# A change to a kernel

A Trainium2 kernel in raw Bass. Each change is traced through the code before it is run; then its result is given, and at the end why.

## The inputs

From the reference program:

~~~python
D_MODEL = 1024
BATCH = 1
SEQ = 256
DEPTH = 2
N_A_LAYERS = DEPTH // 2
N_B_LAYERS = DEPTH - N_A_LAYERS
CHUNK = 128
A_EXPAND = 2
A_WIDTH = A_EXPAND * D_MODEL
A_GROUPS = 16
A_GROUP_DIM = A_WIDTH // A_GROUPS
HEAD_DIM = 64
N_Q_HEADS = D_MODEL // HEAD_DIM
N_KV_HEADS = max(1, N_Q_HEADS // 8)
Q_PER_KV = N_Q_HEADS // N_KV_HEADS
B_WIDTH = N_Q_HEADS * HEAD_DIM
KV_WIDTH = N_KV_HEADS * HEAD_DIM
WINDOW = 128
ROPE_THETA = 10000.0
EPS = 1e-5
N_MIXERS = 2
N_RET_LAYERS = (DEPTH + 1) // 2
N_MLA_LAYERS = DEPTH // 2
DN_ALPHA = (2.0 * DEPTH) ** 0.25
DN_BETA = (8.0 * DEPTH) ** -0.25
LN_EPS = 1e-5
ROPE_BASE = 10000.0
RET_HEADS = 4
RET_DK = D_MODEL // RET_HEADS
RET_DV = 2 * RET_DK
RET_HK = RET_HEADS * RET_DK
RET_HV = RET_HEADS * RET_DV
RET_IN = 2 * RET_HK + 2 * RET_HV
RET_CHUNK = 128
MLA_HEADS = 8
MLA_NOPE = 128
MLA_ROPE = 64
MLA_VDIM = 128
MLA_Q_RANK = 384
MLA_KV_RANK = 256
MLA_IN = MLA_Q_RANK + MLA_KV_RANK + MLA_ROPE
MLA_QBLOCK = 128
PEER_HEADS = 8
def setup_inputs(seed=0):
    out = dict(first_inputs(seed))
    for name, value in second_inputs(seed + 1).items():
        if name != "x":
            out[name + "_2"] = value
    return out
def setup_inputs(seed=0):
    import zlib
    import numpy as np
    out = dict(_drawn_inputs(seed))
    spreads = {}
    factors = {'a_norm_g': 5.345,
     'a_ln_g': 8.0,
     'a_ln_b': 8.0,
     'a_bs': 8.0,
     'kv_norm_g': 8.0,
     'b_kv': 4.573,
     'b_norm_g': 8.0,
     'b_bq': 8.0,
     'b_sinks': 3.894,
     'ret_gn_g_2': 8.0,
     'ret_gn_b_2': 8.0,
     'mla_q_norm_2': 8.0,
     'mla_kv_norm_2': 8.0,
     'peer_u_2': 2.94}
    for name, (base, spread) in spreads.items():
        noise = np.random.default_rng([zlib.crc32(name.encode()), seed]).standard_normal(out[name].shape)
        drawn = base * np.exp(spread * noise) if base else spread * noise
        out[name] = __import__('jax').numpy.asarray(drawn.astype(out[name].dtype))
    for name, factor in factors.items():
        out[name] = (out[name] * factor).astype(out[name].dtype)
    return out
~~~

## The kernel

This version passes the check below. Parts that the changes do not touch are left out, as marked.

~~~python
from contextlib import ExitStack
import numpy as np
import concourse.bass as bass
from concourse import mybir
P = 128
T = 256
NB = T // P
D = 1024
DC = D // P
W_A = 2048
RING = 2
SPLIT = 4
GATED = 23
SPAN = 39
MERGED = 3
# ... lines 16 to 20 left out
HEADS_B, KVH, DH = 16, 2, 64
RET_H, RET_DK, RET_DV = 4, 256, 512
MLA_H, Q_RANK, KV_RANK, ROPE = 8, 384, 256, 64
# ... lines 24 to 64 left out
def first_index(stages):
    at, out = 0, {}
# ... lines 67 to 70 left out
SLAB0, N_SLABS = first_index(SLAB_STAGES)
X0, _ = first_index(X_STAGES)
SLABS = dict(SLAB_STAGES)
XTILES = dict(X_STAGES)
# ... lines 75 to 84 left out
def tiles_before(slab):
    return sum(1 for name, count in SLAB_STAGES for n in range(count)
               if gives_tile(name, n) and SLAB0[name] + n < slab and (SLAB0[name] + n) % 4 == slab % 4)
# ... lines 88 to 94 left out
def build(nc, h_kept, slabs, x_in, cols_in, rows_in, ws_in, keys_in, pos_row, pos_col, rope_in, diff_in, out):
    f32, u32, i32 = mybir.dt.float32, mybir.dt.uint32, mybir.dt.int32
    f32r = mybir.dt.float32r
    ALU, ACT, AX = mybir.AluOpType, mybir.ActivationFunctionType, mybir.AxisListType
    ctx = ExitStack()
    with ctx:
        def sb(name, shape, dt=f32):
            return ctx.enter_context(nc.sbuf_tensor(name, shape, dt))
        made = {}
        def sem(name):
            if name not in made:
                made[name] = ctx.enter_context(nc.semaphore(name))
            return made[name]
# ... lines 108 to 129 left out
        st = sb("st", [P, 8, 6])
        mv = sb("mv", [P, 8, 2])
        rstd = sb("rstd", [P, 8])
        mx = sb("mx", [P, 32])
        negm = sb("negm", [P, 32])
        rsum = sb("rsum", [P, 32])
        esink = sb("esink", [P, 32])
        idle = sb("idle", [P, 1])
        rden = sb("rden", [P, 32])
        GG = [ctx.enter_context(nc.psum_tensor(f"GG{i}", [P, 2, 512], f32)) for i in range(2)]
        G = [GG[i // 2][:, i % 2, :] for i in range(4)]
        XX = [ctx.enter_context(nc.psum_tensor(f"XX{i}", [P, 2, 512], f32)) for i in range(2)]
        X = [XX[i // 2][:, i % 2, :] for i in range(4)]
# ... lines 143 to 154 left out
        def bc(ap, axis, n):
            shape = list(ap.shape)
# ... lines 157 to 176 left out
        B_sink = area(32000, 16)
# ... lines 178 to 183 left out
        B_qT = area(5888, DC, T)
# ... lines 185 to 213 left out
        M_c = area(0, NB, 768)
# ... lines 215 to 219 left out
        M_qn = area(4864, MLA_H, T)
        M_qr = area(6912, NB, 512)
        M_qrT = area(7936, 4, T)
# ... lines 223 to 226 left out
        M_oTh = area_r("M_oTh", 21248, DC, T)
# ... lines 228 to 253 left out
        QUERIES = SLABS["pq0"] - MERGED
# ... lines 255 to 265 left out
        half_done = sem("half_done")
        g_free = [sem(f"g_free{i}") for i in range(4)]
        x_full = sem("x_full")
        x_free = [sem(f"x_free{i}") for i in range(4)]
        dve_step, act_step, pool_step = sem("dve_step"), sem("act_step"), sem("pool_step")
# ... lines 271 to 279 left out
        def at(n, size):
            return bass.ds(n * size, size) if not isinstance(n, int) else slice(n * size, (n + 1) * size)
        def flat(ap):
            names = "abcd"[:len(ap.shape) - 1]
            return ap.rearrange(f"p {' '.join(names)} -> p ({' '.join(names)})")
# ... lines 285 to 288 left out
        def x_read(eng, stage, i=None):
            tiles = range(max(0, XTILES[stage] - 4), XTILES[stage]) if i is None else [i]
# ... lines 291 to 293 left out
        def g_tile(eng, stage, j, n):
            s = SLAB0[stage] + j
            eng.wait_ge(half_done, n * 2 + 2 * (SLAB0[stage] + 1))
            return G[s % 4], g_free[s % 4]
        def w_tile(eng, stage, g, b):
# ... lines 299 to 301 left out
            else:
                eng.wait_ge(half_done, 2 * (SLAB0[stage] + WIDE[stage] * (g + 1)))
            return G[s % 4], g_free[s % 4]
        def g_read(eng, stage):
            for n in range(max(0, SLABS[stage] - 4), SLABS[stage]):
                if gives_tile(stage, n):
                    s = SLAB0[stage] + n
                    eng.wait_ge(g_free[s % 4], tiles_before(s) + 1)
# ... lines 310 to 337 left out
        def _(pe):
# ... lines 339 to 349 left out
            def bank_free(s, r):
                before = tiles_before(s)
                if before or not isinstance(r, int) or r:
                    pe.wait_ge(g_free[s % 4], r + before)
# ... lines 354 to 368 left out
            def project_wide(stage, src, ready=None, first=0, needed=lambda p, half: 2 * p + half + 1, following=None):
# ... lines 370 to 374 left out
                for g in range(first, groups):
# ... lines 376 to 378 left out
                    for p in range(per - 2 if tail else per):
                        for half in range(2):
                            inputs_ready(g, p, half)
                            wide_half(stage, g, p, half, src, range(NB)).then_inc(half_done, 1)
                    if tail:
# ... lines 384 to 388 left out
                        for p, half in ((per - 2, 0), (per - 2, 1), (per - 1, 0)):
                            wide_half(stage, g, p, half, src, [1]).then_inc(half_done, 1)
                        wide_half(stage, g, per - 1, 1, src, [1], [0])
                        following()
                        wide_half(stage, g, per - 1, 1, src, [1], [1]).then_inc(half_done, 1)
            def lead_part(s, out, b, chunks, src, rounded, rest, first, final, between=None, transposed=None):
# ... lines 395 to 407 left out
                def rest_of_activations(half):
# ... lines 409 to 413 left out
                    if b == 1:
                        last.then_inc(half_done, 1)
# ... lines 416 to 447 left out
            def project_slab(s, r, src, k, rows, between=None):
                hi, lo = src
                bank_free(s, r)
                bank = G[s % 4]
                for half in range(2):
# ... lines 453 to 464 left out
                    last.then_inc(half_done, 1)
# ... lines 466 to 473 left out
            def project_merged(l, m):
                s0, pair = SLAB0[f"pq{l}"] + MERGED, m % 2
                s = s0 + m
                if m < 2:
                    for i in range(2):
                        pe.wait_ge(g_free[2 * pair + i], tiles_before(s0 + 2 * pair + i))
                else:
                    pe.wait_ge(*pair_taken(l, m))
                for half in range(2):
                    q = half_ready(s, 0, half)
                    parts = [(4 * half + i, a, slice(i * 256 + a * P, i * 256 + (a + 1) * P)) for i in range(4) for a in range(2)]
# ... lines 485 to 490 left out
                    last.then_inc(half_done, 1)
# ... lines 492 to 530 left out
            def release_used():
                for stage, i in used:
                    pe.wait_ge(x_full, X0[stage] + i + 1)
                    pe.sem_inc(half_done, 1)
                used.clear()
            def attention(name, scores, transposes, values, between=None):
                for kind, k in attention_order(name):
                    stage = f"{name}_{kind}{k}"
                    if kind == "t":
                        if between is not None:
                            between(k, 0)
                        pe.wait_ge(sem(f"p_{name}"), k + 1)
                    if kind == "v":
                        for u in VALUES_OF[name][k]:
                            x_read(pe, f"{name}_t{u}")
                    if kind == "k":
                        if k % 2 == 0:
                            half_ready(SLAB0["m_kv1"], 0, k // 2)
                        keys_values(4 + k, x_begin(stage, 0))
                        if k % 2:
                            half_used(stage, 0)
                        continue
                    if (kind, name) == ("s", "m") and k in (4, 6):
                        x_read(pe, f"m_k{k - 4}")
                    if (kind, name) == ("v", "m") and k >= 2:
                        x_read(pe, f"m_k{2 * k - 3}")
                    tile = x_begin(stage, 0)
                    if kind == "s":
                        last = scores(k, tile)
                    elif kind == "v":
                        last = values(k, tile)
                    else:
                        for to, src in transposes(k):
                            last = nc.tensor.transpose(tile[:, to:to + P], src, ident[:, :])
                    last.then_inc(x_full, 1)
                    if kind == "t":
                        release_used()
                        if between is not None:
                            between(k, 1)
# ... lines 570 to 604 left out
            def gate_chunk(n):
# ... lines 606 to 614 left out
                if c % 4 == 3:
                    last.then_inc(half_done, 1)
# ... lines 617 to 627 left out
            transpose_rows("b_qtr", B_q, tiles=(0, 1, 2))
            gate_chunk(0)
            gate_chunk(1)
            transpose_rows("b_qtr", B_q, tiles=(3,))
# ... lines 632 to 653 left out
            def b_values(k, tile):
                b, i = k // 2, k % 2
                for a in range(4):
                    parts = [(2 * (4 * i + a) + e, kc) for e in range(2) for kc in range(b + 1)]
# ... lines 658 to 698 left out
            def experts(l):
                lead_rows(f"pq{l}", hT, lambda i: transpose_block(f"p_tr{l}", h, f"h_mix{l}", 1, [i]), f"rounded_p_tr{l}",
                          lambda i: x_read(pe, f"p_tr{l}", i))
                def scores(i):
                    b, part = SCORES[i]
                    if part == 1:
                        s = SLAB0[f"pq{l}"] + 2
                        pe.wait_ge(g_free[s % 4], tiles_before(s) + 1)
# ... lines 707 to 745 left out
                def gates(x):
# ... lines 747 to 750 left out
                    for q in range(4):
                        to = X[gate_bank(l, x % 2)][:, q * P:(q + 1) * P]
# ... lines 753 to 770 left out
                def v_slab(j, r, first):
                    for a in range(2):
# ... lines 773 to 776 left out
                        last.then_inc(half_done, 1)
# ... lines 778 to 791 left out
                for d in range(2):
                    for j, a in ((2, 0), (2, 1), (3, 0), (3, 1)):
# ... lines 794 to 796 left out
                        elif d:
                            last.then_inc(half_done, 1)
                pe.wait_ge(x_full, y0 + 4)
                pe.sem_inc(half_done, 1)
# ... lines 801 to 902 left out
            def out_half(p, half, parts=(0, 1)):
# ... lines 904 to 910 left out
                if 1 in parts:
                    last.then_inc(half_done, 1)
# ... lines 913 to 921 left out
        def _(act):
            def row(dst, name, loaded="rows_loaded", a=0, n=None):
                n = ROWN[name] if n is None else n
                src = rows_in[0:1, ROW0[name] + a:ROW0[name] + a + n]
                act.dma_start(dst, src.broadcast_to([P, n])).then_inc(sem(loaded), 16)
# ... lines 927 to 935 left out
            def split_half(s, half, r=0):
                j = s % 2
                act.wait_ge(slab_loaded[j][half], r * 32 + 16 * (s // 2 + 1))
                n = 2 * s + half - SPLIT
                if n >= 0:
                    act.wait_ge(half_done, r * 8 + (n + 1))
                n = columns_of(s)
                nc.scalar.activation(w_hi[:, 2 * j + half, 0:n], ring[j][:, half * 1024:half * 1024 + n],
                                     ACT.Copy).then_inc(hi_ready, 1)
            def split(s, r=0):
                for half in range(2):
                    split_half(s, half, r)
# ... lines 948 to 985 left out
            def seam(stage, name, following, first=None):
# ... lines 987 to 996 left out
                if following:
                    split_half(s0, 1)
                    split_half(s0 + 1, 0)
                if first is not None:
                    first()
                if following:
                    split_half(s0 + 1, 1)
                root_block(name, 1)
            def round_T(stage, to, scale=None, tiles=4):
                for i in range(tiles):
                    tile, _ = x_tile(act, stage, i)
                    for dst, g in zip(to, scale or [None]):
                        if g is None:
                            last = nc.scalar.activation(flat(dst[:, 2 * i:2 * i + 2, :]), tile[:, :], ACT.Copy)
                            continue
                        for a in range(min(2, dst.shape[1] - 2 * i)):
# ... lines 1013 to 1022 stand in the diff
                        tile, free = g_tile(act, stage, (first + j) % 4, n)
                        nc.scalar.activation(flat(dst)[:, at(n, 512)], tile[:, :], func).then_inc(free, 1)
            def take_wide(stage, dst, blocks, then={}, done=None):
                def take(g, b):
                    tile, free = w_tile(act, stage, g, b)
                    nc.scalar.activation(dst[:, b, g * 512:(g + 1) * 512], tile[:, :], ACT.Copy
                                         ).then_inc(sem(done) if done else free, 1)
                for j in range(SLABS[stage]):
# ... lines 1031 to 1034 left out
                    if SLAB0[stage] + j + RING < N_SLABS:
                        split(SLAB0[stage] + j + RING)
                    if j in then:
                        then[j]()
                if 1 in blocks:
                    take(SLABS[stage] // 2 - 1, 1)
            def take_rows(stage, dst, every=1):
                for j, n in slabs_of(stage):
                    if j % every == 0:
# ... lines 1044 to 1050 stand in the diff
                        s, row = units[name][k]
                        act.wait_ge(sem(f"max_{name}"), k + 1)
                        n = s.shape[1]
                        if sinks:
                            nc.scalar.activation(esink[:, row:row + n], esink[:, row:row + n], ACT.Exp)
                        tile, free = x_tile(act, stage, 0)
# ... lines 1057 to 1063 stand in the diff
                        tile, free = x_tile(act, stage, 0)
                        nc.scalar.activation(probsT[name][k], tile[:, :], ACT.Copy).then_inc(free, 1)
                    elif kind == "v" and round_to is not None:
                        tile, _ = x_tile(act, stage, 0)
                        nc.scalar.activation(flat(round_to[:, 2 * k:2 * k + 2, :]), tile[:, :], ACT.Copy
                                             ).then_inc(sem(f"rounded_{name}"), 1)
                    if (kind, k) in then:
                        then[kind, k]()
            root_block("a", 0)
            split_half(0, 0)
# ... lines 1074 to 1076 left out
            split_half(0, 1)
            act.wait_ge(sem("a_scale"), 1)
            for g in range(2):
                nc.scalar.activation(xs[:, 1, g * 512:(g + 1) * 512], h[:, 1, g * 512:(g + 1) * 512], ACT.Copy,
                                     scale=rstd[:, 1:2]).then_inc(sem("xs_a"), 1)
# ... lines 1082 to 1098 left out
            def mix_weights():
                act.dma_start(flat(A_ws), ws_in).then_inc(sem("ws_loaded"), 16)
# ... lines 1101 to 1117 left out
            for i in range(8):
                s = SLAB0["a_g"] + i
                act.wait_ge(half_done, 2 * (s + 1))
                nc.scalar.activation(G[s % 4][:, :], G[s % 4][:, :], ACT.Silu).then_inc(sem("a_silu"), 1)
# ... lines 1122 to 1127 left out
            def keep_residual(b, g):
                s = wide_slab("a_out", g, b)
                act.wait_ge(sem("xs_b"), 2 * b + g + 1)
                nc.scalar.activation(h[:, b, g * 512:(g + 1) * 512], G[s % 4][:, :], ACT.Copy).then_inc(g_free[s % 4], 1)
# ... lines 1132 to 1139 left out
            split_half(SLAB0["b_q"] + RING, 0)
            round_tile("b_tr", hKV_hi, 0, "kv_g", "rounded_kv", "b_rest")
            split_half(SLAB0["b_q"] + RING, 1)
            round_tile("b_tr", hKV_hi, 1, "kv_g", "rounded_kv", "b_rest")
            split_half(SLAB0["b_q"] + 1 + RING, 0)
            round_tile("b_tr", hKV_hi, 2, "kv_g", "rounded_kv", "b_rest")
            split_half(SLAB0["b_q"] + 1 + RING, 1)
# ... lines 1147 to 1149 left out
            take_cols("b_g", B_gT, ACT.Silu, count=1)
            tile, free = x_tile(act, "b_ktr", 0)
            act.wait_ge(sem("pads_zero"), 2)
            nc.scalar.activation(flat(B_kTe)[0:64, :], tile[0:64, :], ACT.Copy)
# ... lines 1154 to 1160 stand in the diff
                    nc.scalar.activation(flat(B_gT)[:, j * 512:(j + 1) * 512], tile[:, :], ACT.Silu).then_inc(free, 1)
# ... lines 1162 to 1168 stand in the diff
                ("t", 9): last_gates})
            seam("b_out", "fin", "r_v", lambda: round_block("r_tr", hT_hi, 0))
            round_block("r_tr", hT_hi, 1)
            take_wide("r_v", R_vh, (0, 1), done="rounded_r_v")
# ... lines 1173 to 1179 left out
            for i in range(RET_H):
                act.wait_ge(sem("r_s_scaled"), i + 1)
                nc.scalar.activation(flat(R_sh[:, i, :, :]), X[(X0["r_s"] + i) % 4][:, :], ACT.Copy
                                     ).then_inc(sem("rounded_r_s"), 1)
            for i in range(8):
                tile, free = x_tile(act, "r_y", i)
                nc.scalar.activation(R_y[:, i % 2, (i // 2) * RET_DV:(i // 2 + 1) * RET_DV], tile[:, :],
                                     ACT.Copy).then_inc(free, 1)
# ... lines 1188 to 1197 left out
            def experts(l):
                round_block(f"p_tr{l}", hT_hi, 1)
                act.wait_ge(sem(f"h_mix{l}"), 2 * NB)
                act.dma_start(flat(keysT), keys_in[l]).then_inc(sem(f"keys_loaded{l}"), 16)
# ... lines 1202 to 1204 left out
                def take_query_columns():
                    for i in range(2):
                        tile, free = x_tile(act, f"p_qt{l}", i)
                        nc.scalar.activation(flat(K_q[:, 2 * i:2 * i + 2, :]), tile[:, :], ACT.Copy).then_inc(free, 1)
# ... lines 1209 to 1214 left out
                def copy_part(m):
                    act.wait_ge(half_done, 2 * (SLAB0[f"pq{l}"] + MERGED + m + 1))
                    if m:
                        act.wait_ge(sem(f"summed{l}"), m)
                    nc.scalar.activation(addend[:, :, :], parts_of(m)[1], ACT.Copy).then_inc(sem(f"part_copied{l}"), 1)
                for n in range(8):
# ... lines 1221 to 1232 left out
                    else:
                        nc.scalar.activation(flat(K_q)[:, at(n, 512)], tile[:, :], ACT.Copy).then_inc(free, 1)
# ... lines 1235 to 1269 left out
                def hot1(x):
# ... lines 1271 to 1274 left out
                    for q in range(4):
                        last = nc.scalar.activation(hot[:, x % 3, q, :], iota[:, :], ACT.Abs,
                                                    bias=picksT[:, 0, 4 * x + q:4 * x + q + 1], scale=-1.0)
                    last.then_inc(sem(f"distance{l}"), 1)
                    act.wait_ge(sem(f"distance{l}"), hot1_count(x))
                    nc.scalar.activation(hot[:, x % 3, :, :], hot[:, x % 3, :, :], ACT.Relu, bias=1.0,
                                         scale=-1.0).then_inc(sem(f"hot1_{l}"), 1)
# ... lines 1282 to 1300 left out
                for n in range(GATED + SPAN, 64):
                    if n == 63:
                        act.wait_ge(half_done, 2 * SLAB0[f"v{l}"] - 1)
                        x_read(act, f"p_w{l}")
                        for j in range(4):
                            nc.scalar.activation(hT_hi[:, j, :], big[:, at(j, T)], ACT.Copy).then_inc(sem(f"gated_hi{l}"), 1)
# ... lines 1307 to 1322 left out
            def round_latents(stage, i, chunks):
                tile, _ = x_tile(act, stage, i)
                for a, c in enumerate(chunks):
                    last = nc.scalar.activation(M_cTh[:, c, :], tile[:, a * T:(a + 1) * T], ACT.Copy, scale=col("m_kvg", c))
                last.then_inc(sem(f"rounded_{stage}"), 1)
            def latent_norm(name, r, a, z):
# ... lines 1329 to 1331 left out
                for b in range(NB):
                    nc.scalar.activation(M_cn[:, b, a:z], M_c[:, b, a:z], ACT.Copy, scale=rstd[:, r + b:r + b + 1]
                                         ).then_inc(sem(f"{name}_ready"), 1)
            def take_keys_values(stage, i, n):
                tile, free = x_tile(act, stage, i)
                if n % 2 == 0:
                    nc.scalar.activation(flat(M_kn[:, n:n + 2, :]), tile[:, :], ACT.Copy).then_inc(free, 1)
# ... lines 1339 to 1346 stand in the diff
                nc.scalar.activation(M_c[:, :, at(n, 256)], tile[:, :].rearrange("p (b n) -> p b n", b=NB),
                                     ACT.Copy).then_inc(free, 1)
                if n == 1:
                    latent_norm("cnk", 0, 0, KV_RANK)
                if n:
                    split(SLAB0["m_in"] + n + RING)
                if n == 1:
                    round_latents("m_ck", 0, (0, 1))
# ... lines 1355 to 1364 stand in the diff
            tile, free = x_tile(act, "m_krt", 0)
            act.wait_ge(sem("pads_zero"), 5)
            nc.scalar.activation(M_krTe[0:64, :], tile[0:64, 0:T], ACT.Copy)
# ... lines 1368 to 1381 stand in the diff
            seam("m_out", "mix1", "pq1", lambda: round_block("p_tr1", hT_hi, 0))
            experts(1)
        @block.vector
        def _(dve):
            taken = [0]
            def link(ins):
                taken[0] += 1
                ins.then_inc(dve_step, 1)
                dve.wait_ge(dve_step, taken[0])
            V = nc.vector
            def stats(name, rows, centered, gathered=None, middle=None):
                k = 0
                parts = []
                for r in rows:
                    n = r.shape[1]
# ... lines 1397 to 1407 left out
                if centered:
                    V.tensor_scalar(rstd[:, 0:n], mv[:, 0:n, 1], EPS, None, ALU.add).then_inc(sem(f"var_{name}"), 1)
                else:
                    link(V.tensor_tensor(rstd[:, 0:n], mv[:, 0:n, 0], mv[:, 0:n, 0], ALU.mult))
                    V.scalar_tensor_tensor(rstd[:, 0:n], rstd[:, 0:n], EPS, mv[:, 0:n, 1], ALU.add,
                                           ALU.add).then_inc(sem(f"var_{name}"), 1)
# ... lines 1414 to 1417 left out
            def variance(name, b, centered):
                link(V.bn_aggr(mv[:, b, :], st[:, 2 * b:2 * b + 2, :].rearrange("p a b -> p (a b)")))
                mean, var, r = mv[:, b, 0:1], mv[:, b, 1:2], rstd[:, b:b + 1]
                if centered:
                    V.tensor_scalar(r, var, EPS, None, ALU.add).then_inc(sem(f"var_{name}"), 1)
                else:
                    link(V.tensor_scalar(r, mean, mean, EPS, ALU.mult, ALU.add))
                    V.tensor_scalar(r, r, var, None, ALU.add).then_inc(sem(f"var_{name}"), 1)
# ... lines 1426 to 1430 left out
            def norm_block(name, tiles, w, b, between=None):
# ... lines 1432 to 1439 left out
                for g, (tile, free) in enumerate(tiles):
                    V.scalar_tensor_tensor(half_row(h, b, g), tile, rstd[:, b:b + 1], w[:, 1, g * 512:(g + 1) * 512],
                                           ALU.mult, ALU.add).then_inc(sem(f"h_{name}"), 1)
# ... lines 1443 to 1447 left out
            def rest_tile(stage, hi, lo, n, g=None, rounded=None, done=None):
# ... lines 1449 to 1455 left out
                else:
                    for c in range(4):
                        last = V.scalar_tensor_tensor(lo[:, 4 * i + c, b * P:(b + 1) * P], tile[:, c * P:(c + 1) * P],
                                                      col(g, 4 * i + c), hi[:, 4 * i + c, b * P:(b + 1) * P],
                                                      ALU.mult, ALU.subtract)
                last.then_inc(sem(done) if done else free, 1)
            def rest_T(stage, to, scale=None, tiles=4):
                for i in range(tiles):
                    tile, free = x_tile(dve, stage, i)
                    dve.wait_ge(sem(f"rounded_{stage}"), i + 1)
                    for (hi, lo), g in zip(to, scale or [None]):
                        if g is None:
                            last = V.tensor_tensor(flat(lo[:, 2 * i:2 * i + 2, :]), tile[:, :],
                                                   flat(hi[:, 2 * i:2 * i + 2, :]), ALU.subtract)
                            continue
                        for a in range(min(2, lo.shape[1] - 2 * i)):
                            last = V.scalar_tensor_tensor(lo[:, 2 * i + a, :], tile[:, a * T:(a + 1) * T],
                                                          col(g, 2 * i + a), hi[:, 2 * i + a, :], ALU.mult, ALU.subtract)
                    last.then_inc(free, 1)
# ... lines 1475 to 1484 stand in the diff
                     for q in range(4)]
                x1, x2 = x[:, :, :, 0:32], x[:, :, :, 32:64]
                cos, sin = bc(table[:, :, 0, :], 2, n), bc(table[:, :, 1, :], 2, n)
# ... lines 1488 to 1491 left out
                V.tensor_tensor(x1, t[0], t[1], ALU.subtract)
                V.tensor_tensor(x2, t[2], t[3], ALU.add).then_inc(done, 1)
            def rotate_bank(x, n, table, tmp, outs, done):
                nb = x.shape[1]
# ... lines 1496 to 1503 left out
                for y in outs:
                    V.tensor_tensor(y[:, :, :, 0:32], x1, t[0], ALU.subtract)
                    last = V.tensor_tensor(y[:, :, :, 32:64], x2, t[1], ALU.add)
                last.then_inc(done, 1)
            def rest_half(s, half):
# ... lines 1509 to 1525 stand in the diff
                    m = slice(row, row + s.shape[1])
                    x_read(dve, f"{name}_s{k}")
                    if sinks:
                        link(V.tensor_tensor(rsum[:, m], rsum[:, m], esink[:, m], ALU.add))
                    link(V.reciprocal(rden[:, m], rsum[:, m]))
                    for u in range(s.shape[1]):
                        last = V.tensor_scalar(s[:, u, :], s[:, u, :], rden[:, row + u:row + u + 1], None, ALU.mult)
                    last.then_inc(sem(f"p_{name}"), 1)
                maximum(0)
                maximum(1)
                for k in range(UNITS[name]):
                    normalize(k)
                    for i in taken_ahead[k] if k in taken_ahead else []:
                        take_values(i)
                    if k + 2 < UNITS[name]:
                        maximum(k + 2)
                    if k in then:
                        then[k]()
                    for i in taken_at[k] if k in taken_at else []:
                        take_values(i)
# ... lines 1546 to 1583 left out
            def decay_rates():
                dve.wait_ge(sem("decay_exp"), 1)
                V.tensor_scalar(R_lg[:, 1, :], R_lg[:, 0, :], -1.0, 1.0, ALU.mult, ALU.add).then_inc(sem("one_minus"), 1)
# ... lines 1587 to 1607 left out
            for b in range(NB):
                parts = [slice(q * 1024, (q + 1) * 1024) for q in range(2)]
# ... lines 1610 to 1629 left out
            for i in range(8):
# ... lines 1631 to 1633 left out
                V.tensor_tensor(G[s % 4][:, :], G[s % 4][:, :], flat(A_y[:, two, :]), ALU.mult).then_inc(sem("a_times"), 1)
# ... lines 1635 to 1638 left out
                dve.sem_inc(g_free[s % 4], 1)
# ... lines 1640 to 1650 left out
            tiles = [first[0], add_part("a_out", 1.0, 1, 0)]
# ... lines 1652 to 1654 left out
            tiles = [first[1], add_part("a_out", 1.0, 1, 1)]
# ... lines 1656 to 1664 left out
            for i in range(4):
# ... lines 1666 to 1668 left out
                link(V.tensor_tensor(tile[:, :], tile[:, :], B_bq[:, g * 512:(g + 1) * 512], ALU.add))
# ... lines 1670 to 1675 left out
            link(V.tensor_tensor(kv, kv, bc(B_bkv, 1, NB), ALU.add))
            rotate_bank(kv[:, :, 0:P].rearrange("p b (g d) -> p b g d", g=KVH), KVH, B_rope, TMP,
                        [B_kdup[:, :, :, a, :] for a in range(2)], sem("k_rotated"))
            dve.wait_ge(sem("pads_zero"), 3)
            V.tensor_copy(B_vz[:, :, :, 64:128], kv[:, :, P:2 * P].rearrange("p b (g d) -> p b g d", g=KVH)
# ... lines 1681 to 1687 stand in the diff
                return tile[:, :].rearrange("p (a k) -> p a k", a=n)
            def b_gated(k):
                b, i = k // 2, k % 2
                for s in (SLAB0["b_g"] + 2 * i, SLAB0["b_g"] + 2 * i + 1):
                    dve.wait_ge(g_free[s % 4], tiles_before(s) + 1)
                tile, free = x_tile(dve, f"b_v{k}", 0)
                V.tensor_tensor(B_yT[:, 4 * i:4 * i + 4, b * P:(b + 1) * P], tile[:, :].rearrange("p (a t) -> p a t", a=4),
                                B_gT[:, 4 * i:4 * i + 4, b * P:(b + 1) * P], ALU.mult).then_inc(free, 1)
                x_read(dve, f"b_v{k}")
# ... lines 1697 to 1703 stand in the diff
            def final_norm(tiles, b):
                inverse_root("fin", b)
                for g, (tile, free) in enumerate(tiles):
                    V.scalar_tensor_tensor(half_row(h, b, g), tile, rstd[:, b:b + 1], fin_g[:, g * 512:(g + 1) * 512],
# ... lines 1708 to 1711 left out
            tiles = [first[0], add_part("b_out", 1.0, 1, 0)]
            dve.wait_ge(sem("lnw_loaded"), 16)
            variance("fin", 0, False)
            final_norm(tiles, 0)
            tiles = [first[1], add_part("b_out", 1.0, 1, 1)]
# ... lines 1717 to 1720 left out
            def r_v_rest(i):
# ... lines 1722 to 1725 left out
                V.tensor_tensor(R_vl[:, b, part], tile[:, :], R_vh[:, b, part], ALU.subtract).then_inc(free, 1)
            dve.wait_ge(sem("diff_loaded"), 16)
            for i in range(RET_H):
                link(V.tensor_scalar(R_D[:, i, :], R_diff[:, 0, :], R_lg[:, 5, i:i + 1], None, ALU.mult))
                V.scalar_tensor_tensor(R_D[:, i, :], R_diff[:, 1, :], R_lg[:, 5, 4 + i:5 + i], R_D[:, i, :], ALU.mult,
                                       ALU.add).then_inc(sem("decay_arg"), 1)
# ... lines 1732 to 1743 left out
            def r_s_rest(i):
                tile, free = x_tile(dve, "r_s", i)
                dve.wait_ge(sem("rounded_r_s"), i + 1)
                V.tensor_tensor(flat(R_sl[:, i, :, :]), tile[:, :], flat(R_sh[:, i, :, :]), ALU.subtract).then_inc(free, 1)
# ... lines 1748 to 1760 left out
            V.tensor_scalar(rstd[:, 0:8], mv[:, 0:8, 1], EPS, None, ALU.add).then_inc(sem("var_gn"), 1)
# ... lines 1762 to 1773 left out
            for i in range(8):
# ... lines 1775 to 1780 left out
                dve.wait_ge(g_free[s % 4], tiles_before(s) + 1)
# ... lines 1782 to 1791 left out
            def top16(src, best, index, keep_up):
                n, width = len(src), src[0].shape[1]
# ... lines 1794 to 1807 left out
            def experts(l):
                rest_block(f"p_tr{l}", *hT, 1)
                V.memset(big[:, GATED * 512:22528], 1.0).then_inc(sem(f"ungated{l}"), 1)
                def sum_parts(m):
                    first = parts_of(m)[0]
                    to = first if m >= QUERIES else K_q[:, 2 * (MERGED + m):2 * (MERGED + m) + 2, :]
                    dve.wait_ge(sem(f"part_copied{l}"), m + 1)
                    V.tensor_tensor(to, first, addend[:, :, :], ALU.add).then_inc(sem(f"summed{l}"), 1)
# ... lines 1816 to 1881 left out
                V.memset(flat(K_cand), 1.0).then_inc(sem(f"ungated{l}"), 1)
# ... lines 1883 to 1886 left out
                for b in range(NB):
# ... lines 1888 to 1891 left out
                    V.scalar_tensor_tensor(lo, gate, GATE_UNIT, hi, ALU.mult, ALU.subtract).then_inc(free, 1)
# ... lines 1893 to 1959 left out
                def gated(j, key):
# ... lines 1961 to 1963 left out
                    V.tensor_tensor(hT_lo[:, j, :], x, hT_hi[:, j, :], ALU.subtract).then_inc(sem(f"gated_split{l}"), 1)
                def rest_of_weights(j, it):
                    slot = (s0 + j // 2) % RING
                    dve.wait_ge(hi_ready, it * 4 + (2 * s0 + j + 1))
                    V.tensor_tensor(w_lo[:, 2 * slot + j % 2, :], ring[slot][:, (j % 2) * 1024:(j % 2 + 1) * 1024],
                                    w_hi[:, 2 * slot + j % 2, :], ALU.subtract).then_inc(split_ready, 1)
                dve.wait_ge(split_ready, 2 * (s0 + RING))
                with dve.Fori(1, 32) as it:
                    for j in range(4):
                        dve.wait_ge(half_done, it * 4 + (2 * s0 + j - 3))
# ... lines 1974 to 1977 left out
                def add_experts(b):
                    tiles = []
                    for d in range(2):
                        tile, free = x_tile(dve, f"p_y{l}", 2 * b + d)
                        link(V.scalar_tensor_tensor(tile[:, :], half_row(h, b, d), ALPHA, tile[:, :], ALU.mult, ALU.add))
                        last = V.bn_stats(st[:, 2 * b + d, :], tile[:, :])
                        tiles.append((tile[:, :], free))
                    link(last)
                    return tiles
                norm_block(f"ffn{l}", add_experts(0), ffn_w, 0)
                norm_block(f"ffn{l}", add_experts(1), ffn_w, 1,
# ... lines 1989 to 2003 stand in the diff
                link(last)
                for b in range(NB):
                    last = V.tensor_scalar(rstd[:, r + b:r + b + 1], rstd[:, r + b:r + b + 1], mv[:, b, 1:2], None, ALU.add)
                last.then_inc(sem(f"var_{name}"), 1)
                dve.wait_ge(sem(f"std_{name}"), 1)
                V.reciprocal(rstd[:, r:r + NB], rstd[:, r:r + NB]).then_inc(sem(f"inverse_{name}"), 1)
            def rest_latents(stage, i, chunks):
                tile, free = x_tile(dve, stage, i)
                dve.wait_ge(sem(f"rounded_{stage}"), i + 1)
                for a, c in enumerate(chunks):
# ... lines 2014 to 2022 stand in the diff
            for a in range(2):
                last = V.tensor_copy(M_kr[:, :, a, :], M_c[:, :, 640:704])
            last.then_inc(sem("kr_rotated"), 1)
            rest_latents("m_ct", 0, (2, 3))
            rest_latents("m_ct", 1, (4,))
            for i in range(2):
                tile, free = x_tile(dve, "m_qr", i)
                rotate_bank(tile[:, :].rearrange("p (b n d) -> p b n d", b=NB, n=4), 4, rope_row, M_tmp,
# ... lines 2031 to 2037 stand in the diff
                two = slice(2 * i, 2 * i + 2)
                V.tensor_tensor(flat(M_oTl[:, two, :]), tile[:, :], flat(M_oTh[:, two, :]), ALU.subtract).then_inc(free, 1)
# ... lines 2040 to 2046 stand in the diff
                norm_block("mix1", [first[b], add_part("m_out", ALPHA, 1, b)], lnw, b,
                           (lambda: rest_block("p_tr1", *hT, 0)) if b else None)
            experts(1)
        @block.gpsimd
        def _(pool):
            taken = [0]
            def link(ins):
                taken[0] += 1
                ins.then_inc(pool_step, 1)
                pool.wait_ge(pool_step, taken[0])
# ... lines 2057 to 2062 left out
            def split(first, last):
                def one(s, r):
                    j, n = s % 2, columns_of(s)
                    for half in range(2):
                        pool.wait_ge(hi_ready, r * 8 + (2 * s + half + 1))
                        Q.tensor_tensor(w_lo[:, 2 * j + half, 0:n], ring[j][:, half * 1024:half * 1024 + n],
                                        w_hi[:, 2 * j + half, 0:n], ALU.subtract).then_inc(split_ready, 1)
                n = (last - first) // 4
                if n > 1:
                    with pool.Fori(0, n) as it:
                        for j in range(4):
                            one(first + j, it)
                    first += 4 * n
                for s in range(first, last):
                    one(s, 0)
# ... lines 2078 to 2093 left out
            pool.wait_ge(half_done, 2 * SLAB0["b_q"])
            pool.wait_ge(split_ready, 2 * (SLAB0["b_q"] + RING))
            for i, (a, part) in enumerate(((B_kTe, slice(64, P)), (B_kTo, slice(0, 64)), (B_vz, slice(0, P)))):
                Q.memset(flat(a)[part, :], 0.0).then_inc(sem("pads_zero"), 1)
# ... lines 2098 to 2101 left out
            pool.wait_ge(split_ready, 2 * SLAB0["m_in"])
            split(SLAB0["m_in"], SLAB0["m_in"] + RING)
            pool.wait_ge(half_done, 2 * SLAB0["m_in"])
            pool.wait_ge(split_ready, 2 * (SLAB0["m_in"] + RING))
# ... lines 2106 to 2110 left out
def kernel(**inputs):
# ... lines 2112 to 2115 left out
    def halves(s):
        n, _, k, width = s.shape
# ... lines 2118 to 2161 left out
    slabs = np.empty((N_SLABS, P, 2048), f32)
# ... lines 2163 to 2213 left out
~~~

## The check

Each version is built for the chip and then run in the instruction-level simulator with its race detector on. The run must end, and the outputs must be finite and agree with the reference within bounds. A version can fail by a data race, a semaphore race, a deadlock, NaN or inf, wrong values, a read of memory that it has not written, or a refusal by the build. The simulator fills memory that was never written with NaN and refuses most reads of bytes that still belong to an earlier tile.

## Change 1, to the kernel above

~~~diff
--- before.py
+++ after.py
@@ -1013,10 +1013,10 @@
                             last = nc.scalar.activation(dst[:, 2 * i + a, :], tile[:, a * T:(a + 1) * T], ACT.Copy,
                                                         scale=col(g, 2 * i + a))
                     last.then_inc(sem(f"rounded_{stage}"), 1)
-            def take_T(stage, dst, tiles=(0, 2)):
+            def take_T(stage, dst, scale, tiles=(0, 2)):
                 for i in tiles:
                     tile, free = x_tile(act, stage, i)
-                    nc.scalar.activation(flat(dst[:, 2 * i:2 * i + 2, :]), tile[:, :], ACT.Copy).then_inc(free, 1)
+                    nc.scalar.activation(flat(dst[:, 2 * i:2 * i + 2, :]), tile[:, :], ACT.Copy, scale=scale).then_inc(free, 1)
             def take_cols(stage, dst, func=ACT.Copy, every=1, first=0, count=None):
                 for j, n in slabs_of(stage, first, count):
                     if j % every == 0:
@@ -1044,7 +1044,7 @@
                         tile, free = g_tile(act, stage, j, n)
                         nc.scalar.activation(dst[:, :, at(n, 256)], tile[:, :].rearrange("p (b n) -> p b n", b=NB),
                                              ACT.Copy).then_inc(free, 1)
-            def attention(name, sinks, scale, round_to=None, then={}):
+            def attention(name, sinks, round_to=None, then={}):
                 for kind, k in attention_order(name):
                     stage = f"{name}_{kind}{k}"
                     if kind == "s":
@@ -1057,7 +1057,7 @@
                         for u in range(n):
                             keys = s.shape[2]
                             last = nc.scalar.activation(s[:, u, :], tile[:, u * keys:(u + 1) * keys], ACT.Exp,
-                                                        bias=negm[:, row + u:row + u + 1], scale=scale,
+                                                        bias=negm[:, row + u:row + u + 1],
                                                         accum_out=rsum[:, row + u:row + u + 1])
                         last.then_inc(free, 1)
                     elif kind == "t":
@@ -1154,7 +1154,7 @@
             nc.scalar.activation(flat(B_kTo)[64:128, :], tile[64:128, :], ACT.Copy).then_inc(free, 1)
             act.dma_start(flat(R_diff), diff_in).then_inc(sem("diff_loaded"), 16)
             row(fin_g, "fin_g", "lnw_loaded")
-            take_T("b_qtr", B_qT)
+            take_T("b_qtr", B_qT, DH ** -0.5)
             def take_gates(slabs):
                 for j in slabs:
                     tile, free = g_tile(act, "b_g", j, j)
@@ -1162,7 +1162,7 @@
             def last_gates():
                 take_gates([3])
                 split_half(SLAB0["b_out"] + 1, 1)
-            attention("b", True, DH ** -0.5, then={
+            attention("b", True, then={
                 ("t", 0): lambda: split_half(SLAB0["b_g"] + 3, 0), ("t", 1): lambda: split_half(SLAB0["b_g"] + 3, 1),
                 ("t", 3): lambda: split_half(SLAB0["b_out"], 0), ("t", 5): lambda: split_half(SLAB0["b_out"], 1),
                 ("t", 7): lambda: split_half(SLAB0["b_out"] + 1, 0), ("s", 11): lambda: take_gates([1, 2]),
@@ -1339,8 +1339,8 @@
                 else:
                     nc.scalar.activation(M_v[:, :, (n - 1) * P:(n + 1) * P], tile[:, :].rearrange("p (b n) -> p b n", b=NB),
                                          ACT.Copy).then_inc(free, 1)
-                if n == 7:
-                    split(SLAB0["m_out"] + 1)
+                if n > 5:
+                    split_half(SLAB0["m_out"] + 1, n - 6)
             split(SLAB0["m_in"] + RING)
             for n in range(3):
                 tile, free = g_tile(act, "m_in", n, n)
@@ -1355,10 +1355,10 @@
             latent_norm("cnq", NB, KV_RANK, KV_RANK + Q_RANK)
             for hd in range(2):
                 take_keys_values("m_kv", hd, hd)
+            round_latents("m_ct", 0, (2, 3))
+            round_latents("m_ct", 1, (4,))
             split_half(SLAB0["m_q"] + 1, 0)
             take_keys_values("m_kv", 2, 2)
-            round_latents("m_ct", 0, (2, 3))
-            round_latents("m_ct", 1, (4,))
             take_keys_values("m_kw", 0, 3)
             split_half(SLAB0["m_q"] + 1, 1)
             split(SLAB0["m_q"] + 2)
@@ -1368,14 +1368,15 @@
             nc.scalar.activation(M_krTo[64:128, :], tile[64:128, 0:T], ACT.Copy).then_inc(free, 1)
             for i in range(4):
                 tile, free = x_tile(act, "m_qo" if i == 3 else "m_qn", i % 3)
-                nc.scalar.activation(flat(M_qn)[:, 512 * i:512 * (i + 1)], tile[:, :], ACT.Copy).then_inc(free, 1)
+                nc.scalar.activation(flat(M_qn)[:, 512 * i:512 * (i + 1)], tile[:, :], ACT.Copy,
+                                     scale=float(P + ROPE) ** -0.5).then_inc(free, 1)
                 if i == 1:
                     split_half(SLAB0["m_kv1"], 0)
                 if i == 2:
-                    take_T("m_qrt", M_qrT, (1,))
+                    take_T("m_qrt", M_qrT, float(P + ROPE) ** -0.5, (1,))
                     split_half(SLAB0["m_kv1"], 1)
             split_half(SLAB0["m_out"], 0)
-            attention("m", False, float(P + ROPE) ** -0.5, M_oTh, {
+            attention("m", False, M_oTh, {
                 **{("k", i): lambda i=i: take_keys_values(f"m_k{i}", 0, 4 + i) for i in range(4)},
                 ("s", 3): lambda: split_half(SLAB0["m_out"], 1),
                 ("t", 6): lambda: split_half(SLAB0["m_out"] + 2, 0), ("t", 7): lambda: split_half(SLAB0["m_out"] + 2, 1)})
@@ -1475,10 +1476,10 @@
             def split(hi, lo, x):
                 link(V.tensor_copy(hi, x))
                 return V.tensor_tensor(lo, x, hi, ALU.subtract)
-            def take_T(stage, dst, tiles=(1, 3)):
+            def take_T(stage, dst, scale, tiles=(1, 3)):
                 for i in tiles:
                     tile, free = x_tile(dve, stage, i)
-                    V.tensor_copy(flat(dst[:, 2 * i:2 * i + 2, :]), tile[:, :]).then_inc(free, 1)
+                    V.tensor_scalar(flat(dst[:, 2 * i:2 * i + 2, :]), tile[:, :], scale, None, ALU.mult).then_inc(free, 1)
             def rotate(x, n, table, tmp, done):
                 nb = x.shape[1]
                 t = [tmp[:, q * (nb * n * 32):(q + 1) * (nb * n * 32)].rearrange("p (b n f) -> p b n f", b=nb, n=n)
@@ -1509,17 +1510,18 @@
                 dve.wait_ge(hi_ready, 2 * s + half + 1)
                 V.tensor_tensor(w_lo[:, 2 * (s % 2) + half, :], ring[s % 2][:, half * 1024:(half + 1) * 1024],
                                 w_hi[:, 2 * (s % 2) + half, :], ALU.subtract).then_inc(split_ready, 1)
-            def attention(name, sinks, scale, prepare, take_values, taken_at, then={}, taken_ahead={}):
+            def attention(name, sinks, prepare, take_values, taken_at, then={}, taken_ahead={}):
                 def maximum(k):
                     s, row = units[name][k]
                     m = slice(row, row + s.shape[1])
-                    link(V.tensor_reduce(mx[:, m], prepare(k), AX.X, ALU.max))
-                    if sinks:
-                        head = row % 16
-                        sink = B_sink[:, head:head + s.shape[1]]
-                        link(V.scalar_tensor_tensor(mx[:, m], mx[:, m], scale, sink, ALU.mult, ALU.max))
-                        V.tensor_tensor(esink[:, m], sink, mx[:, m], ALU.subtract)
-                    V.tensor_scalar(negm[:, m], mx[:, m], -1.0 if sinks else -scale, None, ALU.mult
+                    if not sinks:
+                        V.tensor_reduce(negm[:, m], prepare(k), AX.X, ALU.max, negate=True).then_inc(sem(f"max_{name}"), 1)
+                        return
+                    link(V.tensor_reduce(mx[:, m], prepare(k), AX.X, ALU.max, negate=True))
+                    head = row % 16
+                    link(V.scalar_tensor_tensor(negm[:, m], B_sink[:, head:head + s.shape[1]], -1.0, mx[:, m],
+                                                ALU.mult, ALU.min))
+                    V.tensor_tensor(esink[:, m], B_sink[:, head:head + s.shape[1]], negm[:, m], ALU.add
                                     ).then_inc(sem(f"max_{name}"), 1)
                 def normalize(k):
                     s, row = units[name][k]
@@ -1681,7 +1683,7 @@
                           ).then_inc(sem("vz_ready"), 1)
             dve.wait_ge(sem("vz_ready"), 1)
             dve.sem_inc(free, 1)
-            take_T("b_qtr", B_qT)
+            take_T("b_qtr", B_qT, DH ** -0.5)
             def b_unit(k):
                 n = units["b"][k][0].shape[1]
                 tile, _ = x_tile(dve, f"b_s{k}", 0)
@@ -1697,7 +1699,7 @@
                 split(*[x[:, 4 * i:4 * i + 4, b * P:(b + 1) * P] for x in (B_yh, B_yl, B_yT)]
                       ).then_inc(sem("b_y_ready"), 1)
             dve.wait_ge(split_ready, 2 * (SLAB0["b_g"] + 3))
-            attention("b", True, DH ** -0.5, b_unit, b_gated, {10: [0], 11: [2, 1, 3]}, {
+            attention("b", True, b_unit, b_gated, {10: [0], 11: [2, 1, 3]}, {
                 2: lambda: rest_half(SLAB0["b_g"] + 3, 0), 3: lambda: rest_half(SLAB0["b_g"] + 3, 1),
                 5: lambda: rest_half(SLAB0["b_out"], 0), 7: lambda: rest_half(SLAB0["b_out"], 1),
                 9: lambda: rest_half(SLAB0["b_out"] + 1, 0), 11: lambda: rest_half(SLAB0["b_out"] + 1, 1)})
@@ -1989,15 +1991,15 @@
                            (lambda: rest_block("m_tr", *hT, 0)) if l == 0 else None)
             experts(0)
             rest_block("m_tr", *hT, 1)
-            def latent_variance(name, r, a, z, slabs):
-                for n in slabs:
-                    s = SLAB0["m_in"] + n
-                    dve.wait_ge(g_free[s % 4], tiles_before(s) + 1)
-                for b in range(NB):
-                    last = V.bn_stats(st[:, b, :], M_c[:, b, a:z])
+            def latent_stats(n, parts):
+                dve.wait_ge(half_done, 2 * (SLAB0["m_in"] + n + 1))
+                bank = G[(SLAB0["m_in"] + n) % 4][:, :].rearrange("p (b n) -> p b n", b=NB)
+                for i, (to, at, width) in enumerate(parts):
+                    last = V.bn_stats(to, bank[:, i // (len(parts) // NB), at:at + width])
                 link(last)
-                for b in range(NB):
-                    last = V.bn_aggr(mv[:, b, :], st[:, b, :])
+            def latent_variance(name, r, gathered):
+                for b, parts in enumerate(gathered):
+                    last = V.bn_aggr(mv[:, b, :], parts)
                 link(last)
                 for b in range(NB):
                     last = V.tensor_scalar(rstd[:, r + b:r + b + 1], mv[:, b, 0:1], mv[:, b, 0:1], EPS, ALU.mult, ALU.add)
@@ -2014,9 +2016,12 @@
                     last = V.scalar_tensor_tensor(M_cTl[:, c, :], tile[:, a * T:(a + 1) * T], col("m_kvg", c),
                                                   M_cTh[:, c, :], ALU.mult, ALU.subtract)
                 last.then_inc(free, 1)
-            latent_variance("cnk", 0, 0, KV_RANK, (0,))
+            latent_stats(0, [(st[:, b, :], 0, 256) for b in range(NB)])
+            latent_variance("cnk", 0, [st[:, b, :] for b in range(NB)])
             rest_latents("m_ck", 0, (0, 1))
-            latent_variance("cnq", NB, KV_RANK, KV_RANK + Q_RANK, (1, 2))
+            latent_stats(1, [(st[:, 3 * b + i, :], 128 * i, 128) for b in range(NB) for i in range(2)])
+            latent_stats(2, [(st[:, 3 * b + 2, :], 0, 128) for b in range(NB)])
+            latent_variance("cnq", NB, [st[:, 3 * b:3 * b + 3, :].rearrange("p a b -> p (a b)") for b in range(NB)])
             kr = M_c[:, :, 640:704].unsqueeze(2)
             rotate(kr, 1, rope_row, M_tmp, sem("kr_rot"))
             dve.wait_ge(sem("kr_rot"), 1)
@@ -2031,7 +2036,7 @@
                             [M_qr[:, :, i * 256:(i + 1) * 256].rearrange("p b (n d) -> p b n d", n=4)], sem("mq_rotated"))
                 dve.wait_ge(sem("mq_rotated"), i + 1)
                 dve.sem_inc(free, 1)
-            take_T("m_qrt", M_qrT, (0,))
+            take_T("m_qrt", M_qrT, float(P + ROPE) ** -0.5, (0,))
             def m_rest(i):
                 tile, free = x_tile(dve, f"m_v{i}", 0)
                 dve.wait_ge(sem("rounded_m"), i + 1)
@@ -2040,7 +2045,7 @@
             def m_unit(k):
                 tile, _ = x_tile(dve, f"m_s{k}", 0)
                 return tile[:, :].rearrange("p (b k) -> p b k", b=NB)
-            attention("m", False, float(P + ROPE) ** -0.5, m_unit, m_rest, {6: [1], 7: [2, 3]}, taken_ahead={4: [0]})
+            attention("m", False, m_unit, m_rest, {6: [1], 7: [2, 3]}, taken_ahead={4: [0]})
             first = add_first("m_out", ALPHA)
             dve.wait_ge(sem("lnw_loaded"), 16 * 7)
             for b in range(NB):
~~~

### Trace

1. The diff, hunk by hunk.
- ScalarE `take_T`: gains `scale`; the Copy out of an `X` tile now multiplies.
- ScalarE `attention`: loses `scale`; the Exp keeps `bias=negm`, `accum_out=rsum`.
- ScalarE calls for "b": `B_qT` scaled by `DH ** -0.5`.
- `take_keys_values`: `split(m_out+1)` at n == 7 becomes half 0 at n = 6, half 1 at n = 7; touches `hi_ready`, `half_done`, `w_hi`.
- `round_latents("m_ct", ...)` moves ahead of `split_half(m_q+1, 0)` and `take_keys_values("m_kv", 2, 2)`.
- `M_qn` and `M_qrT` tile 1 scaled by 192 ** -0.5 on ScalarE.
- VectorE `take_T`: `tensor_copy` becomes `tensor_scalar` mult.
- VectorE `maximum`: reduce with `negate=True`; writes `negm`, `mx`, `esink`; increments `max_{name}`.
- VectorE calls for "b" and "m": scale arguments moved.
- `latent_variance` splits into `latent_stats` (reads PSUM `G[(SLAB0["m_in"]+n)%4]` after `half_done`) and an aggregation over `st`; the `g_free` waits go.

2. Scaling. For "b", ScalarE takes tiles (0, 2) and VectorE (1, 3) of `b_qtr`, so all eight chunks of `B_qT` get 1/8. For "m", `M_qn` gets the scale for i = 0..3, and `M_qrT` tile 1 on ScalarE, tile 0 on VectorE. Both parts of the score carry 192 ** -0.5, and the Exp with no scale sees scale·q·k. The scale is applied once on each path. A float immediate with a PSUM input and an SBUF output is a legal operand on both engines.

3. `maximum`. With sinks: `mx` = −max(s); `negm` = min(−sink, −max) = −max(sink, max), the old value; `esink` = sink + negm = sink − max, also the old value. Each read-after-write is closed by `link`, and `max_b` is incremented by the last writer, after `negm` completed. Without sinks, `negm` is written by the reduce that itself increments `max_m`; ScalarE waits `max_{name}` ≥ k+1. One increment per k remains. The Trainium skill does not say anything of `negate=True`; the arithmetic holds if it negates the result.

4. `split_half(m_out+1, n-6)`. The order of splits on ScalarE: `m_out` half 0 before attention, half 1 at ("s", 3), `m_out+1` halves at ("k", 2) and ("k", 3), `m_out+2` at ("t", 6), ("t", 7). Does ("k", 2) come after ("s", 3), so that `hi_ready` counts stay in order? TensorE calls `x_read` on `m_k{k-4}` before scores 4 and 6; `attention_order` is left out, so the position is not shown. With s = m_out+1, half 0 waits `half_done` ≥ 2s − 4 + 1 = 2·m_out − 1, half 1 waits 2·m_out. TensorE calls `half_used` only for odd k, and `release_used` adds the increments after a "t" stage. Whether the increment needed at ("k", 2) is issued before ScalarE must free something is decided in left-out lines.

5. Moved `round_latents("m_ct")`. It waits on `x_tile(act, "m_ct", i)`, whose transposes need `cnq_ready`, incremented by `latent_norm("cnq")` earlier on ScalarE. A cycle would arise if TensorE needs `split m_q+1` half 0, or the free of `m_kv` tile 2, before the `m_ct` transposes. The TensorE order there is left out; no cycle follows from printed lines.

6. `latent_stats` shapes. n = 0: two parts, `len(parts)//NB` = 1, i = 0, 1 pick blocks 0, 1, columns 0:256, into `st[:,0]`, `st[:,1]`: latent columns 0..255, equal to `KV_RANK`. n = 1: four parts, divisor 2, blocks 0, 0, 1, 1, columns 0:128 and 128:256, into `st` rows 0, 1, 3, 4: latent columns 256..511. n = 2: blocks 0, 1, columns 0:128, rows 2, 5: columns 512..639. So each block gathers 3 × 128 = 384 = `Q_RANK` columns, rows 0:3 and 3:6, inside `[P, 8, 6]`. Rows 0 and 1 are rewritten after the `cnk` `bn_aggr`, which is linked. Indices are right.

7. Who else touches bank `G[(m_in+n)%4]`? ScalarE:
`tile, free = g_tile(act, "m_in", n, n)` waits `half_done` ≥ 2n + 2(SLAB0+1), then
`nc.scalar.activation(M_c[:, :, at(n, 256)], tile...).then_inc(free, 1)`.
VectorE: `dve.wait_ge(half_done, 2 * (SLAB0["m_in"] + n + 1))`, the same value, then `bn_stats` from the same bank. For n = 0 both engines are released at `half_done` = 2·S+2 (S = SLAB0["m_in"]), n = 1 at 2S+4, n = 2 at 2S+6. Is there a line that orders the two readers? The old code waited `g_free[s%4]` ≥ `tiles_before(s)+1` and read `M_c` in SBUF; that wait is removed. For n = 0, ScalarE arrives from `split(m_in+RING)` and VectorE from `rest_block("m_tr", ..., 1)`; neither waits on the other's read. `G[i]` is 512 fp32, one bank, all 128 partitions. The Trainium skill, PSUM — Partial Sum Buffer, states that two different engines on one bank and quadrant at once collide, a ScalarE read against a VectorE read included. The two reads at n = 0 are unordered on one bank.

8. For n = 1: ScalarE copies slab 1 and then runs `latent_norm("cnk")`; VectorE reads slab 1 after `rest_latents("m_ck", 0)`, which waits `rounded_m_ck`, incremented by ScalarE after its slab 1 copy. That pair is ordered. For n = 2: ScalarE copies slab 2 right after `round_latents("m_ck")`; VectorE reads bank 2 after `latent_stats(1)`. Both follow `rounded_m_ck` = 1 and `half_done` 2S+6, with nothing between them: a second unordered pair.

9. Reuse of the banks. `g_free` is still incremented by ScalarE alone, so `bank_free` lets TensorE overwrite once ScalarE has copied. Bank 0's VectorE read precedes `var_cnk`, on which `cnk_ready` and the `m_ck` transposes hang; banks 1 and 2 precede `var_cnq`. A later TensorE write is ordered only if it follows those transposes; that TensorE order is left out.

10. The removed wait had a second duty. `kr = M_c[:, :, 640:704]` lies in slab 2 (columns 512..767), written by ScalarE's n = 2 copy; `rotate(kr, ...)` reads and rewrites it on VectorE. Before, the `g_free` wait for slab 2 ordered it. Now `latent_variance("cnq")` still has `dve.wait_ge(sem("std_cnq"), 1)`, produced by ScalarE in `latent_norm("cnq")`, issued after the slab 2 copy. The chain runs through a later ScalarE instruction rather than the copy's own increment; the body lines are left out, so this is likely but not shown closed.

11. Weighing. The arithmetic of steps 2, 3 and 6 holds. Steps 4 and 5 show no cycle in printed lines, and both lie later in time than the first latent read. The earliest fault is step 7: VectorE's `bn_stats` and ScalarE's copy read the same PSUM bank at `half_done` = 2S+2 with no ordering between them on any schedule, repeated for slab 2. The doubt is whether the detector flags a read against a read; the stated rule counts it as a collision. The forecast is a data race, a PSUM bank conflict on the `m_in` bank.

Verdict before the run: it fails with a data race (chance of passing: 22 in 100).

### Result

The version failed with a data race.

~~~text
PsumBankConflict: PSUM bank conflict (core 0): Activation READ(GG0) and the earlier DVE READ(GG0) both use PSUM bank 1, partitions 0-31, and nothing orders them: the earlier instruction is DVE instruction #1629 and engine Activation is only synchronized with DVE instructions through #1627.
Prior Instruction I-17696 : DVE BNStats out=[dt.float32@st_set+6:[[48, 128], [1, 6]]] in=[dt.float32@GG0_set+768:[[1024, 128], [1, 256]]]  update:S[dve_step]++1
Current Instruction I-13791 : ACT Activation wait:S[half_done]>=428 out=[dt.float32@big_set:[[32768, 128], [768, 2], [1, 256]]] in=[dt.float32@GG0_set+512:[[1024, 128], [1, 512]], 0, 1, 0] func=ActivationFunctionType.Copy  update:S[g_free1]++1
~~~

## Trying a fix

Step 7 found it: ACT's wait `half_done`>=428 is 2S+2, so S is 213 and slab 0 lies in bank 1 of GG0. DVE #1629 is block 1's `bn_stats`; ACT is ordered only through #1627. Step 8's slab 2 pair needs the same `bn_stats`-to-copy order; slab 1 has one.

~~~diff
--- before.py
+++ after.py
@@ -1345,4 +1345,6 @@
             for n in range(3):
                 tile, free = g_tile(act, "m_in", n, n)
+                if n != 1:
+                    act.wait_ge(sem("latents_read"), n + 1)
                 nc.scalar.activation(M_c[:, :, at(n, 256)], tile[:, :].rearrange("p (b n) -> p b n", b=NB),
                                      ACT.Copy).then_inc(free, 1)
@@ -1997,5 +1999,6 @@
                 for i, (to, at, width) in enumerate(parts):
                     last = V.bn_stats(to, bank[:, i // (len(parts) // NB), at:at + width])
-                link(last)
+                last.then_inc(sem("latents_read"), 1)
+                dve.wait_ge(sem("latents_read"), n + 1)
             def latent_variance(name, r, gathered):
                 for b, parts in enumerate(gathered):
~~~

The copies of slabs 0 and 2 now follow completed `bn_stats` reads, and their `g_free` increments cover those reads. Slab 1 keeps the opposite order; waiting there would close a cycle through `std_cnk`. VectorE reaches each awaited read using only earlier ScalarE work, so no deadlock is expected. Remaining risks are one more semaphore, later reuse of slab 1's bank, and the left-out or reordered parts of steps 4, 5 and 10. Chance of passing: 82 in 100.

The patched version passed the check.

The run confirms both added orders together, with no deadlock or semaphore failure; it was not run on a chip. The patch cures the fault and keeps the PSUM reads; the copies of slabs 0 and 2 now wait for VectorE. Slab 2 "needs the same `bn_stats`-to-copy order" is false: either order ends the overlap. The forecast on reuse of slab 1's bank and on deadlock guessed at left-out lines. Neither wait was tested alone.

## Why change 1 failed

The rule comes from the Trainium skill, PSUM — Partial Sum Buffer: two engines on one bank and quadrant at once collide, read against read included.

Before the change, VectorE waited on `g_free`, which ScalarE's copy increments, and then read `M_c` in SBUF. It did not touch the bank at all.

By that page a run on a chip goes wrong if the reads overlap in time: status 1004, and colliding readers mostly get wrong data (not run).

The trace in hindsight. Step 7 decided it: the same `half_done` value releases both readers of slab 0's bank.

The bank labels in two steps are false:
- Step 9, "Bank 0's VectorE read" and "banks 1 and 2": slabs 213, 214 and 215 sit in `G[1]`, `G[2]` and `G[3]`.
- Step 8, "VectorE reads bank 2": slab 2 is in `G[3]`.

Step 3's "`esink` = sink + negm = sink − max" is false where the sink exceeds the row maximum: the value is sink − max(sink, max), which is still the old value.

The message settles step 11's doubt: read against read is flagged. Step 8's second pair was not reported, and the patched version closes it with `latents_read`.

Steps 3, 4, 5, 9 and 10 rested on left-out lines or a guess. The patched version keeps the lines of steps 3 to 5, leaves slab 1's bank freed by ScalarE alone, and adds no `g_free` wait before `rotate(kr, ...)`. Its pass clears these in the simulator only.

To carry over. When a change moves a VectorE read from an SBUF copy to the PSUM bank itself, list the other engines that read or write that bank in the same quadrants and find what orders each of them against the read. A shared wait on the producer does not order two readers, and the dropped wait may also have guarded the bank's reuse and later reads of the copy.
